# A change to a kernel

A Trainium2 kernel in Tile. Each change is traced through the code before it is run; then its result is given, and at the end why.

## The inputs

From the reference program:

~~~python
D_MODEL = 1024
BATCH = 1
SEQ = 256
DEPTH = 1
FOX_HEADS = 8
FOX_HEAD_DIM = 64
FOX_WIDTH = FOX_HEADS * FOX_HEAD_DIM
RET_HEADS = 4
RET_HEAD_DIM = 128
RET_WIDTH = RET_HEADS * RET_HEAD_DIM
MIX_WIDTH = FOX_WIDTH + RET_WIDTH
D_FF = 4 * D_MODEL
Q_BLOCK = 128
RET_CHUNK = 128
ROPE_BASE = 10000.0
EPS = 1e-6
N_MOD = 6
IN_COLS = 4 * FOX_WIDTH + FOX_HEADS + 4 * RET_WIDTH
DEPTH_2 = 2
NSA_HEADS = 8
NSA_KV_GROUPS = 2
NSA_HPG = NSA_HEADS // NSA_KV_GROUPS
NSA_HEAD_DIM = 64
NSA_WIDTH = NSA_HEADS * NSA_HEAD_DIM
NSA_KV_WIDTH = NSA_KV_GROUPS * NSA_HEAD_DIM
NSA_N_KV = 6
CMP_BLOCK = 32
CMP_STRIDE = 16
SEL_BLOCK = 64
SEL_TOP_N = 16
WINDOW = 512
NSA_QBLOCK = 64
POOL_WINDOWS = (2, 4, 8, 16)
POOL_GROUPS = len(POOL_WINDOWS)
POOL_WIDTH = D_MODEL - NSA_WIDTH
POOL_GROUP_DIM = POOL_WIDTH // POOL_GROUPS
A_IN = NSA_WIDTH + NSA_N_KV * NSA_KV_WIDTH + 3 * NSA_HEADS + POOL_WIDTH
GLA_HEADS = 4
GLA_KEY_WIDTH = D_MODEL // 2
GLA_VAL_WIDTH = D_MODEL
GLA_GATE_RANK = 16
def setup_inputs(seed=0):
    out = dict(first_inputs(seed))
    for name, value in second_inputs(seed + 1).items():
        if name != "x":
            out[name + "_2"] = value
    return out
def setup_inputs(seed=0):
    import zlib
    import numpy as np
    out = dict(_drawn_inputs(seed))
    spreads = {}
    factors = {'q_norm_gain': 8.0,
     'k_norm_gain': 8.0,
     'fox_out_gain': 8.0,
     'ret_out_gain': 7.239,
     'a_cmp_pos_2': 7.672,
     'a_cmp_b1_2': 54.69,
     'c_gate_b_2': 5.543}
    for name, (base, spread) in spreads.items():
        noise = np.random.default_rng([zlib.crc32(name.encode()), seed]).standard_normal(out[name].shape)
        drawn = base * np.exp(spread * noise) if base else spread * noise
        out[name] = __import__('jax').numpy.asarray(drawn.astype(out[name].dtype))
    for name, factor in factors.items():
        out[name] = (out[name] * factor).astype(out[name].dtype)
    return out
~~~

## The kernel

This version passes the check below. Parts that the changes do not touch are left out, as marked.

~~~python
import math
from contextlib import ExitStack
import numpy as np
import concourse.bass as bass
import concourse.tile as tile
from concourse import mybir
from concourse._compat import with_exitstack
F32 = mybir.dt.float32
F32R = mybir.dt.float32r
BF16 = mybir.dt.bfloat16
U8 = mybir.dt.uint8
AF = mybir.ActivationFunctionType
ALU = mybir.AluOpType
AX = mybir.AxisListType
PSUM = bass.MemoryType.PSUM
P = 128
D = 1024
KT = 8
ALPHA = 4 ** 0.25
EPS = 1e-6
LN_EPS = 1e-5
NEG = -1e30
UNIT = 1088
C_ID, C_TRI, C_ONE, C_BTRI, C_SUF, C_MASK, C_GLA = (128 * i for i in range(7))
C_CMPA = 896
C_CMPM = C_CMPA + 32
C_END = C_CMPM + 32
V_C = 0
V_BADA = V_C + 8
V_GMIX = V_BADA + 48
V_GQ = V_GMIX + 8
V_GK = V_GQ + 1
V_BF = V_GK + 1
V_LN = V_BF + 8
V_PSC = V_LN + 64
V_NG = V_PSC + 4
V_POS = V_NG + 8
V_B1 = V_POS + 32
V_END = V_B1 + 2
@with_exitstack
def net(ctx: ExitStack, tc: tile.TileContext, a: dict, out: bass.AP):
    nc = tc.nc
    nc.scalar.preload_act_table_set("natural_log_exp_and_others")
    one = ctx.enter_context(tc.tile_pool(name="one", bufs=1))
    wp = ctx.enter_context(tc.tile_pool(name="wp", bufs=1))
    sp = ctx.enter_context(tc.tile_pool(name="sp", bufs=1))
    ps = ctx.enter_context(tc.tile_pool(name="ps", bufs=1, space=PSUM))
    uid = [0]
    def nm(s):
        uid[0] += 1
        return f"{s}_{uid[0]}"
    def b4(dt=F32, s="b4"):
        return sp.tile([P, 1056], dt, tag="b4", bufs=10, name=nm(s))[:, :1024]
    def b2(dt=F32, s="b2"):
        return sp.tile([P, 512], dt, tag="b2", bufs=10, name=nm(s))
    def aug():
        return sp.tile([P, 1056], F32, tag="b4", bufs=10, name=nm("aug")).rearrange("p (j h n) -> p j h n", j=2, h=8)
    def sm(n, s="sm", dt=F32, p=P):
        return sp.tile([P, n], dt, tag="sm%d" % (32 if n <= 32 else 128), bufs=24 if n <= 32 else 5, name=nm(s))[:p]
    def xt(s="x"):
        return sp.tile([P, 1024], F32, tag="x", bufs=4, name=nm(s))
    def actT(s):
        return sp.tile([P, KT, 256], F32R, tag="actT", bufs=4, name=nm(s))
    def bankA(s="pa"):
        return ps.tile([P, 512], F32, tag="A", bufs=6, name=nm(s))
    def bankT(s="pt"):
        return ps.tile([P, 512], F32, tag="T", bufs=2, name=nm(s))
    V, S, G, T = nc.vector, nc.scalar, nc.gpsimd, nc.tensor
    def tt(o, x, y, op, e=None):
        (e or V).tensor_tensor(o, x, y, op=op)
    def mm(o, l, r, start, stop):
        T.matmul(o, l, r, start=start, stop=stop)
    def mm3(o, lhs, rhs, start, stop):
        (lh, ll), (rh, rl) = lhs, rhs
        mm(o, lh, rl, start, False)
        mm(o, ll, rh, False, False)
        mm(o, lh, rh, False, stop)
    cst = one.tile([P, C_END], F32, name="cst")
    vec = one.tile([P, V_END], F32, name="vec")
    xin = [xt("x0"), xt("x1")]
    nc.sync.dma_start(vec, a["vec"])
    for t in range(2):
        nc.sync.dma_start(xin[t], a["x"][t * P:(t + 1) * P, :])
    nc.sync.dma_start(cst, a["cst"])
    ident = cst[:, C_ID:C_ID + P]
    tri = cst[:, C_TRI:C_TRI + P]
    ones = cst[:, C_ONE:C_ONE + P]
    identb = one.tile([P, P], BF16, name="identb")
    maskb = one.tile([P, P], BF16, name="maskb")
    glam = one.tile([P, P], U8, name="glam")
    G.tensor_copy(identb, ident)
    G.tensor_copy(maskb, cst[:, C_MASK:C_MASK + P])
    G.tensor_copy(glam, cst[:, C_GLA:C_GLA + P])
    def load(src, n, ada=False):
        raw = wp.tile([P, 1024 if ada else UNIT], F32, tag="rada" if ada else "raw", bufs=2 if ada else 3, name=nm("raw"))
        nc.sync.dma_start(raw[:, :n], src)
        return raw[:, :n]
    def unit(src, n, e=None):
        raw = load(src, n)
        hi = wp.tile([P, UNIT], F32R, tag="wh", bufs=7, name=nm("wh"))[:, :n]
        lo = wp.tile([P, UNIT], F32R, tag="wl", bufs=7, name=nm("wl"))[:, :n]
        S.copy(hi, raw)
        tt(lo, raw, hi.bitcast(F32), ALU.subtract, e)
        return hi, lo
    def rstd(v, n):
        y = sm(n, "rs")
        w = sm(n, "rw")
        S.activation(w, v, AF.Ln)
        S.activation(y, w, AF.Exp, scale=-0.5)
        if n == 1:
            V.tensor_scalar(w, y, y, v, op0=ALU.mult, op1=ALU.mult)
        else:
            tt(w, y, y, ALU.mult)
            tt(w, w, v, ALU.mult)
        V.tensor_scalar(w, w, -0.5, 1.5, op0=ALU.mult, op1=ALU.add)
        r = sm(n, "rr")
        tt(r, y, w, ALU.mult)
        return r
    def bc(v, n):
        return v.unsqueeze(2).to_broadcast([v.shape[0], v.shape[1], n])
    def g3(x, k):
        return x.rearrange("p (k n) -> p k n", k=k)
    def transposes(src, n=4):
        pt = bankT()
        for i in range(n):
            T.transpose(pt[:, i * P:(i + 1) * P], src[:, i * P:(i + 1) * P], ident)
        return pt
    def split_T(src, t, hi, lo, g=None, b=None, k0=0, nk=8):
        for h in range(nk // 4):
            pt = g3(transposes(src[:, h * 512:(h + 1) * 512]), 4)
            ks = slice(k0 + 4 * h, k0 + 4 * h + 4)
            ho, lo_ = hi[:, ks, t * P:(t + 1) * P], lo[:, ks, t * P:(t + 1) * P]
            if g is None:
                S.copy(ho, pt)
                tt(lo_, pt, ho.bitcast(F32), ALU.subtract)
                continue
            h32 = g3(b2(s="h32"), 4)
            tt(h32, pt, bc(g[:, ks], P), ALU.mult)
            if b is not None:
                tt(h32, h32, bc(b[:, ks], P), ALU.add)
            S.copy(ho, h32)
            tt(lo_, h32, ho.bitcast(F32), ALU.subtract)
    def pair(hi, lo, k, t):
        return hi[:, k, t * P:(t + 1) * P], lo[:, k, t * P:(t + 1) * P]
    class Units:
        def __init__(self, src, idx, ncol, nk):
            self.src, self.idx, self.ncol, self.nk, self.got = src, idx, ncol, nk, {}
        def get(self, k):
            u = k // self.nk
            if u not in self.got:
                hi, lo = unit(self.src[self.idx + u, :, :self.nk * self.ncol], self.nk * self.ncol)
                self.got[u] = (g3(hi, self.nk), g3(lo, self.nk))
            hi, lo = self.got[u]
            return hi[:, k % self.nk], lo[:, k % self.nk]
    def proj_ts(h, us, t):
        acc = bankA("pj")
        for k in range(KT):
            mm3(acc[:, :us.ncol], pair(*h, k, t), us.get(k), k == 0, k == KT - 1)
        return acc
    def proj_ws(h, src, idx):
        acc = bankA("pw")
        for j in range(2):
            hi, lo = unit(src[idx + j, :, :1024], 1024)
            hi, lo = g3(hi, KT), g3(lo, KT)
            o = acc[:, j * 256:(j + 1) * 256]
            for k in range(KT):
                mm(o, hi[:, k], h[1][:, k], k == 0, False)
                mm(o, lo[:, k], h[0][:, k], False, False)
                mm(o, hi[:, k], h[0][:, k], False, k == KT - 1)
        return g3(acc, 2)
    cs = one.tile([P, 8], F32, name="cs")
    e8 = sm(8)
    S.activation(e8, vec[:, V_C:V_C + 8], AF.Exp, scale=-1.0)
    V.tensor_scalar(e8, e8, 1.0, None, op0=ALU.add)
    r8 = sm(8)
    V.reciprocal(r8, e8)
    tt(cs, vec[:, V_C:V_C + 8], r8, ALU.mult)
    modb = one.tile([P, 32], F32, name="modb")
    for i, j in enumerate((0, 1, 3, 4)):
        V.tensor_scalar(modb[:, i * 8:(i + 1) * 8], vec[:, V_BADA + j * 8:V_BADA + j * 8 + 8],
                        1.0 if j in (1, 4) else 0.0, None, op0=ALU.add)
    modc = one.tile([P, 32], F32, name="modc")
    def rms_scale(x, t):
        junk = b4(s="sq")
        ss = sm(1)
        S.activation(junk, x, AF.Square, accum_out=ss)
        v = sm(1)
        V.tensor_scalar(v, ss, 1.0 / D, EPS, op0=ALU.mult, op1=ALU.add)
        return rstd(v, 1)
    xnT = [b4(s="xnT") for _ in range(2)]
    for t in range(2):
        r = rms_scale(xin[t], t)
        xn = b4(s="xn")
        V.tensor_scalar(xn, xin[t], r, None, op0=ALU.mult)
        for h in range(2):
            pt = transposes(xn[:, h * 512:(h + 1) * 512])
            V.tensor_copy(xnT[t][:, h * 512:(h + 1) * 512], pt)
    hA = (actT("hAh"), actT("hAl"))
    ffw = one.tile([P, 64], F32, name="ffw")
    nc.sync.dma_start(ffw, a["w_ff"])
    accs = {}
    ffp = bankT("ffp")
    for kb in range(KT):
        raws = [load(a["w_ada_m"][kb, i], 1024, True) for i in range(2)]
        accA = sm(256, "ada")
        for k in range(KT):
            w = g3(raws[k // 4], 4)[:, k % 4]
            if k == 0:
                V.tensor_scalar(accA, w, cs[:, 0:1], None, op0=ALU.mult)
            else:
                V.scalar_tensor_tensor(accA, w, cs[:, k:k + 1], accA, op0=ALU.mult, op1=ALU.add)
        pm = bankT("pm")
# ... lines 213 to 215 left out
            tt(modc[:, j * 8 + kb:j * 8 + kb + 1], pm[:, j:j + 1], modb[:, j * 8 + kb:j * 8 + kb + 1], ALU.add)
        h32 = sm(256, "h32")
        for t in range(2):
            S.activation(h32[:, t * P:(t + 1) * P], xnT[t][:, kb * P:(kb + 1) * P], AF.Identity,
                         scale=modc[:, 8 + kb:9 + kb], bias=modc[:, kb:kb + 1])
        S.copy(hA[0][:, kb], h32)
        tt(hA[1][:, kb], h32, hA[0][:, kb].bitcast(F32), ALU.subtract)
        wa = unit(a["w_in_a"][kb, :, :1024], 1024, G)
        wb = unit(a["w_in_a"][kb, :, 1024:1536], 512)
        cols = [(w[0][:, c * 512:(c + 1) * 512], w[1][:, c * 512:(c + 1) * 512])
                for w, n in ((wa, 2), (wb, 1)) for c in range(n)]
        for t in range(2):
            for c in range(3):
                if kb == 0:
                    accs[t, c] = bankA("acc")
                mm3(accs[t, c], pair(*hA, kb, t), cols[c], kb == 0, kb == KT - 1)
            mm(ffp[:, t * 8:t * 8 + 8], h32[:, t * P:(t + 1) * P], ffw[:, kb * 8:kb * 8 + 8], kb == 0 and t == 0,
               kb == KT - 1 and t == 1)
    def ada_vec(i):
        acc = b4(s="ada")
        for k in range(KT):
            raw = load(a["w_ada_r"][i, k], 1024, True)
            if k == 0:
                V.tensor_scalar(acc, raw, cs[:, 0:1], None, op0=ALU.mult)
            else:
                V.scalar_tensor_tensor(acc, raw, cs[:, k:k + 1], acc, op0=ALU.mult, op1=ALU.add)
        return acc
    def gate_bc(i, j):
        acc = ada_vec(i)
        for h in range(2):
            row = b2(s="row")[0:1]
            nc.sync.dma_start(row, a["b_gate"][j:j + 1, h * 512:(h + 1) * 512])
            tt(acc[0:1, h * 512:(h + 1) * 512], acc[0:1, h * 512:(h + 1) * 512], row, ALU.add)
        g = b4(s="gate")
        for h in range(2):
            pt = bankT("pg")
            mm(pt, ones, acc[:, h * 512:(h + 1) * 512], True, True)
            S.copy(g[:, h * 512:(h + 1) * 512], pt)
        return g
    def mod_cols(i, j):
        acc = ada_vec(i)
        pt = bankT("pm")
        for k in range(KT):
            mm(pt[:, k:k + 1], acc[:, k * P:(k + 1) * P], ones[:, 0:1], True, True)
        tt(modc[:, j * 8:j * 8 + 8], pt[:, :8], modb[:, j * 8:j * 8 + 8], ALU.add)
    gq = one.tile([P, 1], F32, name="gq")
# ... lines 262 to 264 left out
    def fox_in(t):
        z = sm(8)
        tt(z, ffp[:, t * 8:t * 8 + 8], vec[:, V_BF:V_BF + 8], ALU.add)
        w = sm(8)
        S.activation(w, z, AF.Abs)
        S.activation(w, w, AF.Exp, scale=-1.0)
        S.activation(w, w, AF.Ln, bias=1.0)
        lf = one.tile([P, 8], F32, name=f"logf{t}")
        V.scalar_tensor_tensor(lf, z, 0.0, w, op0=ALU.min, op1=ALU.subtract)
        logf[t] = lf
        ss = sm(16)
        for j in range(2):
            sq = b2(s="sq")
            S.activation(sq, accs[t, j], AF.Square)
            V.tensor_reduce(ss[:, j * 8:j * 8 + 8], g3(sq, 8), axis=AX.X, op=ALU.add)
        v = sm(16)
        V.tensor_scalar(v, ss, 1.0 / 64, EPS, op0=ALU.mult, op1=ALU.add)
        r = rstd(v, 16)
        pc = bankT("cum")
        mm(pc[:, :8], tri, lf, True, t == 0)
        if t == 1:
            mm(pc[:, :8], ones, logf[0], False, True)
        res = aug()
        for j in range(2):
            x = res[:, j]
            G.memset(x[:, :, 64 + j], 1.0)
            if j == 0:
                V.tensor_copy(x[:, :, 65], pc[:, :8])
            else:
                V.tensor_scalar(x[:, :, 64], pc[:, :8], -1.0, None, op0=ALU.mult)
            tt(x[:, :, 0:64], g3(accs[t, j], 8), bc(r[:, j * 8:j * 8 + 8], 64), ALU.mult)
        fv[t] = b2(s="fv")
        S.copy(fv[t], accs[t, 2])
        for j, (d, g) in enumerate(((fqT, gq), (fkT, vec[:, V_GK:V_GK + 1]))):
            d[t] = b4(s="fT")
            for h in range(2):
                pt = bankT("fpt")
                for i in range(4):
                    T.transpose(pt[0:66, i * P:(i + 1) * P], res[:, j, 4 * h + i, :], ident)
                S.activation(d[t][0:66, h * 512:(h + 1) * 512], pt[0:66, :], AF.Identity, scale=g[0:66])
    mixed = (actT("mxh"), actT("mxl"))
    gmix = vec[:, V_GMIX:V_GMIX + 8]
    def sigmoid(src, s):
        o = b2(s=s)
        S.activation(o, src, AF.Exp, scale=-1.0)
        S.activation(o, o, AF.Ln, bias=1.0)
        S.activation(o, o, AF.Exp, scale=-1.0)
        return o
    def fox_core(t):
        nk = t + 1
        hb = 4 // nk
        rs = sm(8)
        o = bankA("fo")
        for b in range(8 // hb):
            lg = bankA("lg")
            lg4 = lg.rearrange("p (h k n) -> p h k n", h=hb, k=nk)
            for i in range(hb):
                h = b * hb + i
                for k in range(nk):
                    mm(lg4[:, i, k], fqT[t][0:66, h * P:(h + 1) * P], fkT[k][0:66, h * P:(h + 1) * P], i + k == 0, False)
            mm(lg4[:, :, t], identb, maskb[:, None, :].to_broadcast([P, hb, P]), False, True)
            nmx = sm(4)
            V.tensor_reduce(nmx[:, :hb], g3(lg, hb), axis=AX.X, op=ALU.max, negate=True)
            p = b2(s="p")
            for i in range(hb):
                h = b * hb + i
                S.activation(g3(p, hb)[:, i], g3(lg, hb)[:, i], AF.Exp, bias=nmx[:, i:i + 1],
                             accum_out=rs[:, h:h + 1])
            pt = transposes(p)
            pT = b2(s="pT")
            V.tensor_copy(pT, pt)
            for i in range(hb):
                h = b * hb + i
                for k in range(nk):
                    j = i * nk + k
                    mm(o[:, h * 64:(h + 1) * 64], pT[:, j * P:(j + 1) * P], fv[k][:, h * 64:(h + 1) * 64],
                       k == 0, k == t)
        ri = sm(8)
        V.reciprocal(ri, rs)
        sq = b2(s="sq")
        S.activation(sq, o, AF.Square)
        ss = sm(8)
        V.tensor_reduce(ss, g3(sq, 8), axis=AX.X, op=ALU.add)
        tt(ss, ss, ri, ALU.mult)
        tt(ss, ss, ri, ALU.mult)
        V.tensor_scalar(ss, ss, 1.0 / 64, EPS, op0=ALU.mult, op1=ALU.add)
        r = rstd(ss, 8)
        tt(r, r, ri, ALU.mult)
        fo = b2(s="fo")
        tt(g3(fo, 8), g3(o, 8), bc(r, 64), ALU.mult)
        return fo
    def fox_out(t, fo, fog):
        tt(fo, fo, sigmoid(fog, "sf"), ALU.mult)
        split_T(fo, t, *mixed, g=gmix, k0=0, nk=4)
    rope = b2(s="rope")
    nc.sync.dma_start(rope, a["rope"])
    dec = b4(s="dec")
    nc.sync.dma_start(dec, a["dec"])
    rT, rv = {}, {}
    def ret_rope(t, j, acc):
        cosf = rope[:, t * 256:t * 256 + P][:, None, :].to_broadcast([P, 4, P])
        sinf = rope[:, t * 256 + P:t * 256 + 2 * P]
        x = g3(acc, 4)
        o, w = b2(s="rp"), b2(s="rw")
        tt(g3(o, 4), x, cosf, ALU.mult)
        for h in range(2):
            d, s_ = slice(h * 64, h * 64 + 64), slice(64 - h * 64, 128 - h * 64)
            tt(g3(w, 4)[:, :, d], x[:, :, s_], sinf[:, d][:, None, :].to_broadcast([P, 4, 64]), ALU.mult)
        tt(o, o, w, ALU.add, G)
        pt = transposes(o)
        rT[t, j] = b2(s="rT")
        S.copy(rT[t, j], pt)
    def ret_core(t):
        sts = []
        for m in range(t + 1):
            st = bankA("st")
            for h in range(4):
                hs = slice(h * P, (h + 1) * P)
                mm(st[:, hs], rT[m, 1][:, hs], rT[t, 0][:, hs], True, True)
            sb = b2(s="st")
            tt(g3(sb, 4), g3(st, 4), g3(dec, 4)[:, :, (t - m) * P:(t - m + 1) * P], ALU.mult)
            sts.append(sb)
        o = bankA("ro")
        for h in range(4):
            hs = slice(h * P, (h + 1) * P)
            for m in range(t + 1):
                mm(o[:, hs], sts[m][:, hs], rv[m][:, hs], m == 0, m == t)
        return head_rms(o, 4, 1.0 / P, EPS)
    def head_rms(o, nh, inv, eps):
        sq = b2(s="sq")
        S.activation(sq, o, AF.Square)
        ss = sm(nh)
        V.tensor_reduce(ss, g3(sq, nh), axis=AX.X, op=ALU.add)
        V.tensor_scalar(ss, ss, inv, eps, op0=ALU.mult, op1=ALU.add)
        r = rstd(ss, nh)
        ro = b2(s="ro")
        tt(g3(ro, nh), g3(o, nh), bc(r, 512 // nh), ALU.mult)
        return ro
    def ret_out(t, ro, rg):
        s = sigmoid(rg, "sr")
        tt(s, s, rg, ALU.mult)
        tt(ro, ro, s, ALU.mult)
        split_T(ro, t, *mixed, g=gmix, k0=4, nk=4)
    for t in range(2):
        fox_in(t)
    grp = [Units(a["w_in_b"], 4 * i, 512, 2) for i in range(5)]
    fo, ro = {}, {}
    for j in range(2):
        for t in range(2):
            acc = proj_ts(hA, grp[j], t)
            ret_rope(t, j, acc)
        fo[j] = fox_core(j)
    for t in range(2):
        acc = proj_ts(hA, grp[2], t)
        rv[t] = b2(s="rv")
        S.copy(rv[t], acc)
    gm = gate_bc(0, 0)
    for t in range(2):
        ro[t] = ret_core(t)
    mod_cols(1, 2)
    mod_cols(2, 3)
    for t in range(2):
        fox_out(t, fo[t], proj_ts(hA, grp[3], t))
    for t in range(2):
        ret_out(t, ro[t], proj_ts(hA, grp[4], t))
    def out_part(src, m, ks):
        us = [unit(src[k], 1024) for k in ks]
        for t in range(2):
            acc = [bankA("wo") for _ in range(2)]
            for (hi, lo), k in zip(us, ks):
                for c in range(2):
                    cs_ = slice(c * 512, (c + 1) * 512)
                    mm3(acc[c], pair(*m, k, t), (hi[:, cs_], lo[:, cs_]), k == ks[0], k == ks[-1])
            yield t, acc
    def mlp(w1a, w1b, w2, h, done):
        NTS = 2
        LATE = 3
        uT = {}
        def relu2(src):
            r = b2(s="relu")
            S.activation(r, src, AF.Relu)
            u = b2(s="sq")
            tt(u, r, r, ALU.mult, G)
            return u
        for t in range(2):
            for p in range(NTS):
                if t == 0:
                    uT[p] = (b2(F32R, "uh"), b2(F32R, "ul"))
                    uT[p, "w"] = Units(w1a, 2 * p, 256, 4)
                acc = proj_ts(h, uT[p, "w"], t)
                r = sm(256, "ur")
                S.activation(r, acc[:, :256], AF.Relu)
                tt(r, r, r, ALU.mult, G)
                pt = g3(transposes(r, 2)[:, :256], 2)
                ho, lo = (g3(x, 2)[:, :, t * P:(t + 1) * P] for x in uT[p])
                S.copy(ho, pt)
                tt(lo, pt, ho.bitcast(F32), ALU.subtract)
        def m1(p):
            acc = proj_ws(h, w1b, 2 * (p - NTS))
            u = relu2(acc.rearrange("p a n -> p (a n)"))
            uT[p] = (b2(F32R, "uh"), b2(F32R, "ul"))
            S.copy(uT[p][0], u)
            tt(uT[p][1], u, uT[p][0].bitcast(F32), ALU.subtract)
        ws = {}
        acc = {}
        def m2(p, t):
            for j in range(2):
                f = 2 * p + j
                if f not in ws:
                    ws[f] = unit(w2[f], 1024)
                hi, lo = ws[f]
                sl = slice(j * 256 + t * P, j * 256 + (t + 1) * P)
                for c in range(2):
                    if (t, c) not in acc:
                        acc[t, c] = bankA("m2")
                    cs_ = slice(c * 512, (c + 1) * 512)
                    mm3(acc[t, c], (uT[p][0][:, sl], uT[p][1][:, sl]), (hi[:, cs_], lo[:, cs_]), f == 0, f == 31)
        for p in range(16):
            if p + 2 < 16 and p + 2 >= NTS:
                m1(p + 2)
            if p < 16 - LATE:
                for t in range(2):
                    m2(p, t)
        for t in range(2):
            for p in range(16 - LATE, 16):
                m2(p, t)
            done(t, (acc[t, 0], acc[t, 1]))
    x1 = [xt("x1a"), xt("x1b")]
    hB = (actT("hBh"), actT("hBl"))
    def add_gated(dst, x, banks, g):
        for c in range(2):
            cs_ = slice(c * 512, (c + 1) * 512)
            w = b2(s="ga")
            tt(w, banks[c], g[:, cs_], ALU.mult)
            tt(dst[:, cs_], w, x[:, cs_], ALU.add)
    for t, acc in out_part(a["w_out"], mixed, (0, 1, 2, 3)):
        add_gated(x1[t], xin[t], acc, gm)
    for t, acc in out_part(a["w_out"], mixed, (4, 5, 6, 7)):
        add_gated(x1[t], x1[t], acc, gm)
        r = rms_scale(x1[t], t)
        xn = b4(s="xn")
        V.tensor_scalar(xn, x1[t], r, None, op0=ALU.mult)
        split_T(xn, t, *hB, g=modc[:, 24:32], b=modc[:, 16:24])
    gf = gate_bc(3, 1)
    x2 = [xt("x2a"), xt("x2b")]
    hC = (actT("hCh"), actT("hCl"))
    def done1(t, banks):
        add_gated(x2[t], x1[t], banks, gf)
        split_T(x2[t], t, *hC)
    mlp(a["m1a"], a["m1b"], a["m1o"], hB, done1)
    def lnv(i):
        return vec[:, V_LN + i * 8:V_LN + i * 8 + 8]
    def ln_bc(i):
        r = []
        for j in range(2):
            x = b4(s="lnb")
            nc.sync.dma_start(x, a["ln_nat"][i + j].unsqueeze(0).to_broadcast([P, 1024]))
            r.append(x)
        return r
    def add_res(y, x, banks, alpha):
        for c in range(2):
            cs_ = slice(c * 512, (c + 1) * 512)
            V.scalar_tensor_tensor(y[:, cs_], x[:, cs_], alpha, banks[c], op0=ALU.mult, op1=ALU.add)
    def layer_norm(banks, x, alpha=ALPHA):
        y = b4(s="y")
        st = sm(12)
        add_res(y, x, banks, alpha)
        for c in range(2):
            cs_ = slice(c * 512, (c + 1) * 512)
            V.bn_stats(st[:, c * 6:c * 6 + 6], y[:, cs_])
        mv = sm(2)
        V.bn_aggr(mv, g3(st, 2))
        v = sm(1)
        V.tensor_scalar(v, mv[:, 1:2], LN_EPS, None, op0=ALU.add)
        r = rstd(v, 1)
        V.tensor_scalar(y, y, mv[:, 0:1], r, op0=ALU.subtract, op1=ALU.mult)
        return y
    def ln_step(t, banks, x, i, nat, h, x_new, alpha=ALPHA):
        z = layer_norm(banks, x, alpha)
        split_T(z, t, *h, g=lnv(i), b=lnv(i + 1))
        tt(x_new, z, nat[0], ALU.mult, G)
        tt(x_new, x_new, nat[1], ALU.add, G)
    nsu = [Units(a["a_in_ts"], 2 * i, n, 4) for i, n in ((0, 256), (1, 268), (2, 268))]
    mixB = (actT("nmh"), actT("nml"))
    vkv = [b2(s="vkv")[:, :256] for _ in range(2)]
    un = [b2(s="un") for _ in range(2)]
    gat = [one.tile([P, 24], F32, name=f"gat{t}") for t in range(2)]
    def nsa_v(t):
        S.copy(vkv[t], proj_ts(hC, nsu[0], t)[:, :256])
    def nsa_u0(t):
        acc = proj_ts(hC, nsu[1], t)
        S.activation(gat[t], acc[:, :24], AF.Exp, scale=-1.0)
        V.tensor_scalar(gat[t], gat[t], 1.0, None, op0=ALU.add)
        V.reciprocal(gat[t], gat[t])
        V.tensor_copy(un[t][:, 0:244], acc[:, 24:268])
    def nsa_u1(t):
        V.tensor_copy(un[t][:, 244:512], proj_ts(hC, nsu[2], t)[:, :268])
    for f in (nsa_v, nsa_u0, nsa_u1):
        f(0)
    cmpw = [b4(s="cw1") for _ in range(2)]
    for j in range(2):
        nc.sync.dma_start(cmpw[j], a["cmp_w1"][j])
    cw2 = one.tile([64, P], F32, name="cw2")
    nc.sync.dma_start(cw2, a["cmp_w2"])
    acc = proj_ws(hC, a["a_in_ws"], 0)
    stk = b4(s="stk").rearrange("p (k g n) -> p k g n", k=2, g=2)
    for g in range(2):
        src = acc[64 * g:64 * g + 64]
        S.copy(stk[0:64, :, g, :], src)
        V.tensor_copy(stk[64:128, :, g, 0:255], src[:, :, 1:256])
    acc = proj_ws(hC, a["a_in_ws"], 2)
    kTg = [b2(s="kTg") for _ in range(2)]
    for g in range(2):
        (S.copy if g == 0 else V.tensor_copy)(kTg[g][0:64], acc[64 * g:64 * g + 64].rearrange("p a n -> p (a n)"))
    qTn = [b4(s="qTn") for _ in range(2)]
    for b in range(2):
        acc = proj_ws(hC, a["a_in_ws"], 4 + 2 * b)
        for t in range(2):
            for par in range(2):
                src = acc[64 * par:64 * par + 64, :, t * P:(t + 1) * P]
                dst = qTn[t][0:64].rearrange("p (h n) -> p h n", h=8)[:, 4 * b + par:4 * b + par + 3:2]
                if par == 0:
                    S.activation(dst, src, AF.Identity, scale=0.125)
                else:
                    V.tensor_scalar(dst, src, 0.125, None, op0=ALU.mult)
    blk = b4(s="blk")[:, :960].rearrange("p (k l g i) -> p k l g i", k=2, l=16, g=2)
# ... lines 591 to 605 left out
    V.tensor_scalar(hw, hw, 0.044715, 1.0, op0=ALU.mult, op1=ALU.add)
    tt(hw, hw, hx, ALU.mult)
    S.activation(hw, hw, AF.Exp, scale=-2.0 * math.sqrt(2.0 / math.pi))
    V.tensor_scalar(hw, hw, 1.0, None, op0=ALU.add)
# ... lines 610 to 618 left out
    vcm = one.tile([15, P], F32, name="vcm")
    V.tensor_copy(vcm, pk[0:15, 64:192])
    def nsa_core(t):
# ... lines 622 to 631 left out
        V.tensor_reduce(mx, w3, axis=AX.X, op=ALU.max)
# ... lines 633 to 636 left out
        V.tensor_reduce(fc, w3, axis=AX.X, op=ALU.add)
# ... lines 638 to 642 left out
        for b in range(2):
            pt = bankT("pct")
            for i in range(4):
                T.transpose(pt[0:15, i * P:(i + 1) * P], w3[:, 4 * b + i, :], ident)
            S.copy(pcT[0:15, b * 512:(b + 1) * 512], pt[0:15, :])
        for g in range(2):
            o = bankA("no")
            oP = [o[64 * par:64 * par + 64, 0:256].rearrange("p (a n) -> p a n", a=2) for par in range(2)]
            for par in range(2):
                rhs = g3(pcT[0:15, g * 512:(g + 1) * 512], 4)[:, par:par + 3:2]
                mm(oP[par], vcm[:, g * 64:g * 64 + 64], rhs, True, False)
            pTs = [[b2(s="npT") for _ in range(nk)] for _ in range(2)]
            for i in range(0, 4, 2 // nk):
                hs = list(range(i, i + 2 // nk))
                lg = bankA("nl")
                lg5 = lg.rearrange("p (h b k n) -> p h b k n", h=len(hs), b=2, k=nk)
                for n, hh in enumerate(hs):
                    h = 4 * g + hh
                    rhs = g3(kTg[g][0:64], 2)[:, :, 0:nk * P]
                    mm(lg5[:, n].rearrange("p b k n -> p b (k n)"), qTn[t][0:64, h * P:(h + 1) * P], rhs, n == 0, False)
                md = lg5[:, :, :, t].rearrange("p h b n -> p (h b) n")
                mm(md, identb, maskb[:, None, :].to_broadcast([P, 2 * len(hs), P]), False, True)
                nm_ = sm(4)
                nb = 2 * len(hs)
                V.tensor_reduce(nm_[:, :nb], g3(lg, nb), axis=AX.X, op=ALU.max, negate=True)
                p = b2(s="np")
                rs = sm(4)
                for q in range(nb):
                    S.activation(g3(p, nb)[:, q], g3(lg, nb)[:, q], AF.Exp, bias=nm_[:, q:q + 1],
                                 accum_out=rs[:, q:q + 1])
                f = sm(4)
# ... lines 674 to 682 left out
                            pass
                for br in range(2):
                    for k in range(nk):
                        dst = g3(pTs[br][k], 4)[:, i:i + len(hs)]
                        (S.copy if (br + k) % 2 else V.tensor_copy)(dst, pt[:, :, br, k])
            for br in range(2):
                for k in range(nk):
                    for par in range(2):
                        rhs = g3(pTs[br][k], 4)[:, par:par + 3:2]
                        mm(oP[par], vkv[k][:, br * P + g * 64:br * P + g * 64 + 64], rhs, False, br == 1 and k == t)
            ho, lo = (m[:, 2 * g:2 * g + 2, t * P:(t + 1) * P] for m in mixB)
            src = g3(o[:, 0:256], 2)
            S.copy(ho, src)
            tt(lo, src, ho.bitcast(F32), ALU.subtract)
    for f in (nsa_v, nsa_u0, nsa_u1):
        f(1)
    for t in range(2):
        nsa_core(t)
    poA, poB = b4(s="poA"), b2(s="poB")
    nc.sync.dma_start(poA, a["poolc"][:, 0:1024])
    nc.sync.dma_start(poB, a["poolc"][:, 1024:1536])
    pw = b2(s="pw")
    nc.sync.dma_start(pw, a["pool_w"])
    for g in range(4):
        gs = slice(g * P, (g + 1) * P)
        pr = bankA("pr")
        mm(pr[:, 0:P], un[0][:, gs], poA[:, g * 256:g * 256 + P], True, True)
        mm(pr[:, P:256], un[0][:, gs], poA[:, g * 256 + P:g * 256 + 256], True, False)
        mm(pr[:, P:256], un[1][:, gs], poB[:, gs], False, True)
        rT_ = sm(256, "prT")
        V.tensor_copy(rT_, pr[:, :256])
        py = bankA("py")
        mm(py[:, :256], pw[:, gs], rT_, True, True)
        sc_ = vec[:, V_PSC + g:V_PSC + g + 1]
        S.activation(mixB[0][:, 4 + g], py[:, :256], AF.Identity, scale=sc_)
        V.scalar_tensor_tensor(mixB[1][:, 4 + g], py[:, :256], sc_, mixB[0][:, 4 + g].bitcast(F32),
                               op0=ALU.mult, op1=ALU.subtract)
    x3 = [xt("x3a"), xt("x3b")]
    hD = (actT("hDh"), actT("hDl"))
    for t, acc in out_part(a["a_out"], mixB, (4, 5, 6, 7)):
        add_res(x3[t], x2[t], acc, ALPHA)
    nat = ln_bc(0)
    for t, acc in out_part(a["a_out"], mixB, (0, 1, 2, 3)):
        ln_step(t, acc, x3[t], 0, nat, hD, x3[t], 1.0)
    x4 = [xt("x4a"), xt("x4b")]
    hE = (actT("hEh"), actT("hEl"))
    nat2 = ln_bc(2)
    mlp(a["m2a"], a["m2b"], a["m2o"], hD, lambda t, b: ln_step(t, b, x3[t], 2, nat2, hE, x4[t]))
    gw2 = b2(s="gw2")
    nc.sync.dma_start(gw2[0:17], a["gla_w2"])
    mixC = (actT("gmh"), actT("gml"))
    gv_u = [Units(a["c_in_v0"], 0, 272, 4), Units(a["c_in_v1"], 0, 512, 2), Units(a["c_in_v2"], 0, 256, 4)]
    vt = [b4(s="vt") for _ in range(2)]
    loga, E, Ei, kuE, bl = {}, {}, {}, {}, {}
    def gla_a(t):
        acc = proj_ts(hE, gv_u[0], t)
        av = sm(16)
        V.tensor_copy(av, acc[:, 0:16])
        S.copy(vt[t][:, 0:256], acc[:, 16:272])
        pt = bankT("pa")
        T.transpose(pt[0:16, 0:P], av, ident)
        aT = sm(P, "aT", p=17)
        G.memset(aT, 1.0)
        V.tensor_copy(aT[0:16], pt[0:16, 0:P])
        z = bankA("gz")
        mm(z, aT, gw2[0:17], True, True)
        w = b2(s="gw")
# ... lines 750 to 752 left out
        V.scalar_tensor_tensor(w, z, 0.0, w, op0=ALU.min, op1=ALU.subtract)
        loga[t] = w
        pb = bankA("gb")
        for h in range(4):
            hs = slice(h * P, (h + 1) * P)
# ... lines 758 to 767 left out
    def gla_v(t, i):
        c0, n = ((256, 512), (768, 256))[i - 1]
        acc = proj_ts(hE, gv_u[i], t)
        (S.copy if i == 1 else V.tensor_copy)(vt[t][:, c0:c0 + n], acc[:, :n])
    gla_a(0)
    gla_v(0, 1)
# ... lines 774 to 781 left out
    for b in range(2):
        acc = proj_ws(hE, a["c_in_k"], 2 * b)
        for t in range(2):
            src = acc[:, :, t * P:(t + 1) * P]
# ... lines 786 to 788 left out
        S.copy(g3(kT0, 4)[:, 2 * b:2 * b + 2], acc[:, :, 0:P])
    sf = bankA("sf")
    mm(sf, cst[:, C_SUF:C_SUF + P], loga[0], True, True)
    sfe = b2(s="sfe")
# ... lines 793 to 796 left out
    for b in range(2):
        pst = bankA("pst")
        for i in range(2):
            h = 2 * b + i
            mm(pst[:, i * 256:(i + 1) * 256], ks[:, h * P:(h + 1) * P], vt[0][:, h * 256:(h + 1) * 256], True, True)
        S.copy(state[:, b * 512:(b + 1) * 512], pst)
    for b in range(2):
        acc = proj_ws(hE, a["c_in_q"], 2 * b)
        for t in range(2):
            hs = slice(2 * b, 2 * b + 2)
            V.scalar_tensor_tensor(g3(qtT[t], 4)[:, hs], acc[:, :, t * P:(t + 1) * P], P ** -0.5, g3(E[t], 4)[:, hs],
                                   op0=ALU.mult, op1=ALU.mult)
    go = {}
    def gla_core(t):
        pa = bankA("att")
        po = bankT("off")
        for h in range(4):
            hs = slice(h * P, (h + 1) * P)
            mm(pa[:, hs], ktT[t][:, hs], qtT[t][:, hs], True, True)
            mm(po[0:64, h * 64:h * 64 + 64], kuT[t][:, h * 64:h * 64 + 64], qtT[t][:, h * P + 64:(h + 1) * P],
               True, True)
        at = b2(s="at")
        G.memset(at, 0.0)
        V.copy_predicated(g3(at, 4), glam[:, None, :].to_broadcast([P, 4, P]), g3(pa, 4))
        S.copy(g3(at[0:64], 4)[:, :, 64:128], g3(po[0:64, 0:256], 4))
        if t == 1:
            qx = b2(s="qx")
            G.tensor_copy(g3(qx, 4)[:, :, 0:64], g3(qtT[1], 4)[:, :, 0:64])
            tt(g3(qx, 4)[:, :, 64:128], g3(qtT[1], 4)[:, :, 64:128],
               g3(E[1], 4)[:, :, 63:64].to_broadcast([P, 4, 64]), ALU.mult)
        res = []
        for b in range(2):
            o = bankA("go")
            for i in range(2):
                h = 2 * b + i
                os_ = slice(i * 256, (i + 1) * 256)
                mm(o[:, os_], at[:, h * P:(h + 1) * P], vt[t][:, h * 256:(h + 1) * 256], True, t == 0)
                if t == 1:
                    mm(o[:, os_], qx[:, h * P:(h + 1) * P], state[:, h * 256:(h + 1) * 256], False, True)
            res.append(head_rms(o, 2, 1.0 / 256, LN_EPS))
        return res
    for t in range(2):
        go[t] = gla_core(t)
    ru = [Units(a["c_in_r"], 4 * i, 512, 2) for i in range(2)]
    for b in range(2):
        for t in range(2):
            acc = proj_ts(hE, ru[b], t)
            s = sigmoid(acc, "gs")
            tt(s, s, acc, ALU.mult)
            tt(s, s, go[t][b], ALU.mult)
            split_T(s, t, *mixC, g=vec[:, V_NG:V_NG + 8], k0=4 * b, nk=4)
    x5 = [xt("x5a"), xt("x5b")]
    hF = (actT("hFh"), actT("hFl"))
    for t, acc in out_part(a["c_out"], mixC, (0, 1, 2, 3)):
        add_res(x5[t], x4[t], acc, ALPHA)
    nat = ln_bc(4)
    for t, acc in out_part(a["c_out"], mixC, (4, 5, 6, 7)):
        ln_step(t, acc, x5[t], 4, nat, hF, x5[t], 1.0)
    natF = ln_bc(6)
    def final(t, banks):
        z = layer_norm(banks, x5[t])
        for c in range(2):
            cs_ = slice(c * 512, (c + 1) * 512)
            tt(z[:, cs_], z[:, cs_], natF[0][:, cs_], ALU.mult)
            tt(z[:, cs_], z[:, cs_], natF[1][:, cs_], ALU.add)
            nc.sync.dma_start(out[t * P:(t + 1) * P, cs_], z[:, cs_])
    mlp(a["m3a"], a["m3b"], a["m3o"], hF, final)
def _constants():
    f = np.float32
    j = np.arange(P)
    c = np.zeros((P, C_END), f)
    c[:, C_ID:C_ID + P] = np.eye(P)
    c[:, C_TRI:C_TRI + P] = j[:, None] <= j[None, :]
    c[:, C_ONE:C_ONE + P] = 1.0
    same = (j[:, None] // 64) == (j[None, :] // 64)
# ... lines 872 to 883 left out
    rope = np.concatenate([cos, cos, -sin, sin], 1).reshape(2, P, 256).transpose(1, 0, 2).reshape(P, 512)
    lg = np.log(1.0 - 2.0 ** (-5.0 - np.arange(4)))
    diff = (np.arange(256)[None, :] - j[:, None]).astype(np.float64)
    dec = np.where(diff[:, None, :] >= 0, np.exp(np.maximum(diff, 0)[:, None, :] * lg[None, :, None]), 0.0) * P ** -0.5
    A = np.zeros((4, 256, 256))
    for g, w in enumerate((2, 4, 8, 16)):
# ... lines 890 to 892 left out
    AT = A.transpose(2, 0, 1)
    pool = np.concatenate([AT[:P].reshape(P, 1024), AT[P:, :, P:].reshape(P, 512)], 1)
    return c, rope.astype(f), dec.reshape(P, 1024).astype(f), pool.astype(f)
def _arrays(i):
    f = np.float32
    A = np.ascontiguousarray
    i = {k: np.asarray(v) for k, v in i.items()}
    c, rope, dec, pool = _constants()
    def cols(v, n):
        return v.reshape(n, P).T
    def ts(w, nk):
        n = w.shape[1]
        return w.reshape(KT // nk, nk, P, n).transpose(0, 2, 1, 3).reshape(KT // nk, P, nk * n)
    def ws(w):
        n = w.shape[1] // P
        return w.reshape(KT, P, n, P).transpose(2, 1, 0, 3).reshape(n, P, 1024)
    def pad(us):
        m = max(u.shape[2] for u in us)
        return np.concatenate([np.pad(u, ((0, 0), (0, 0), (0, m - u.shape[2]))) for u in us], 0)
    v = np.zeros((P, V_END), f)
    v[:, V_C:V_C + 8] = cols(i["c"][0], 8)
# ... lines 914 to 924 left out
    v[:, V_NG:V_NG + 8] = np.tile(cols(i["c_norm_g_2"][0], 2), (1, 4))
# ... lines 926 to 968 left out
def kernel(**inputs):
# ... lines 970 to 973 left out
    for name, x in _arrays(inputs).items():
        arrays[f"in_{name}_dram"] = x
        aps[name] = nc.dram_tensor(f"in_{name}_dram", x.shape, F32, kind="ExternalInput").ap()
    out = nc.dram_tensor("out_0_dram", (256, D), F32, kind="ExternalOutput").ap()
    with tile.TileContext(nc) as tc:
        net(tc, aps, out)
    r = _run(nc, [arrays], core_ids=[0])
    return r.results[0]["out_0_dram"].reshape(1, 256, D)
~~~

## The check

Each version is built for the chip and then run in the instruction-level simulator with its race detector on. The run must end, and the outputs must be finite and agree with the reference within bounds. A version can fail by a data race, a semaphore race, a deadlock, NaN or inf, wrong values, a read of memory that it has not written, or a refusal by the build. The simulator fills memory that was never written with NaN and refuses most reads of bytes that still belong to an earlier tile. Tile gives a tile its slot at its first write; tiles of one tag take their slots in the order in which the code first writes them, while other ready work may be reordered; a deadlock over slots is found when the kernel is built.

## Change 1, to the kernel above

~~~diff
--- before.py
+++ after.py
@@ -62,7 +62,9 @@
     def actT(s):
         return sp.tile([P, KT, 256], F32R, tag="actT", bufs=4, name=nm(s))
     def bankA(s="pa"):
-        return ps.tile([P, 512], F32, tag="A", bufs=6, name=nm(s))
+        return ps.tile([P, 512], F32, tag="A", bufs=4, name=nm(s))
+    def bankL(s="pl"):
+        return ps.tile([P, 512], F32, tag="L", bufs=2, name=nm(s))
     def bankT(s="pt"):
         return ps.tile([P, 512], F32, tag="T", bufs=2, name=nm(s))
     V, S, G, T = nc.vector, nc.scalar, nc.gpsimd, nc.tensor
@@ -152,13 +154,13 @@
                 self.got[u] = (g3(hi, self.nk), g3(lo, self.nk))
             hi, lo = self.got[u]
             return hi[:, k % self.nk], lo[:, k % self.nk]
-    def proj_ts(h, us, t):
-        acc = bankA("pj")
+    def proj_ts(h, us, t, bank=bankA):
+        acc = bank("pj")
         for k in range(KT):
             mm3(acc[:, :us.ncol], pair(*h, k, t), us.get(k), k == 0, k == KT - 1)
         return acc
-    def proj_ws(h, src, idx):
-        acc = bankA("pw")
+    def proj_ws(h, src, idx, bank=bankA):
+        acc = bank("pw")
         for j in range(2):
             hi, lo = unit(src[idx + j, :, :1024], 1024)
             hi, lo = g3(hi, KT), g3(lo, KT)
@@ -227,7 +229,7 @@
         for t in range(2):
             for c in range(3):
                 if kb == 0:
-                    accs[t, c] = bankA("acc")
+                    accs[t, c] = bankA("acc") if c < 2 else bankL("acc")
                 mm3(accs[t, c], pair(*hA, kb, t), cols[c], kb == 0, kb == KT - 1)
             mm(ffp[:, t * 8:t * 8 + 8], h32[:, t * P:(t + 1) * P], ffw[:, kb * 8:kb * 8 + 8], kb == 0 and t == 0,
                kb == KT - 1 and t == 1)
@@ -316,7 +318,7 @@
         rs = sm(8)
         o = bankA("fo")
         for b in range(8 // hb):
-            lg = bankA("lg")
+            lg = bankL("lg")
             lg4 = lg.rearrange("p (h k n) -> p h k n", h=hb, k=nk)
             for i in range(hb):
                 h = b * hb + i
@@ -377,7 +379,7 @@
     def ret_core(t):
         sts = []
         for m in range(t + 1):
-            st = bankA("st")
+            st = bankL("st")
             for h in range(4):
                 hs = slice(h * P, (h + 1) * P)
                 mm(st[:, hs], rT[m, 1][:, hs], rT[t, 0][:, hs], True, True)
@@ -409,11 +411,11 @@
         fox_in(t)
     grp = [Units(a["w_in_b"], 4 * i, 512, 2) for i in range(5)]
     fo, ro = {}, {}
+    for t in range(2):
+        fo[t] = fox_core(t)
     for j in range(2):
         for t in range(2):
-            acc = proj_ts(hA, grp[j], t)
-            ret_rope(t, j, acc)
-        fo[j] = fox_core(j)
+            ret_rope(t, j, proj_ts(hA, grp[j], t))
     for t in range(2):
         acc = proj_ts(hA, grp[2], t)
         rv[t] = b2(s="rv")
@@ -451,7 +453,7 @@
                 if t == 0:
                     uT[p] = (b2(F32R, "uh"), b2(F32R, "ul"))
                     uT[p, "w"] = Units(w1a, 2 * p, 256, 4)
-                acc = proj_ts(h, uT[p, "w"], t)
+                acc = proj_ts(h, uT[p, "w"], t, bankL)
                 r = sm(256, "ur")
                 S.activation(r, acc[:, :256], AF.Relu)
                 tt(r, r, r, ALU.mult, G)
@@ -460,7 +462,7 @@
                 S.copy(ho, pt)
                 tt(lo, pt, ho.bitcast(F32), ALU.subtract)
         def m1(p):
-            acc = proj_ws(h, w1b, 2 * (p - NTS))
+            acc = proj_ws(h, w1b, 2 * (p - NTS), bankL)
             u = relu2(acc.rearrange("p a n -> p (a n)"))
             uT[p] = (b2(F32R, "uh"), b2(F32R, "ul"))
             S.copy(uT[p][0], u)
@@ -559,8 +561,9 @@
         V.tensor_copy(un[t][:, 0:244], acc[:, 24:268])
     def nsa_u1(t):
         V.tensor_copy(un[t][:, 244:512], proj_ts(hC, nsu[2], t)[:, :268])
-    for f in (nsa_v, nsa_u0, nsa_u1):
-        f(0)
+    for t in range(2):
+        nsa_v(t)
+        nsa_u0(t)
     cmpw = [b4(s="cw1") for _ in range(2)]
     for j in range(2):
         nc.sync.dma_start(cmpw[j], a["cmp_w1"][j])
@@ -654,7 +657,7 @@
             pTs = [[b2(s="npT") for _ in range(nk)] for _ in range(2)]
             for i in range(0, 4, 2 // nk):
                 hs = list(range(i, i + 2 // nk))
-                lg = bankA("nl")
+                lg = bankL("nl")
                 lg5 = lg.rearrange("p (h b k n) -> p h b k n", h=len(hs), b=2, k=nk)
                 for n, hh in enumerate(hs):
                     h = 4 * g + hh
@@ -694,10 +697,10 @@
             src = g3(o[:, 0:256], 2)
             S.copy(ho, src)
             tt(lo, src, ho.bitcast(F32), ALU.subtract)
-    for f in (nsa_v, nsa_u0, nsa_u1):
-        f(1)
     for t in range(2):
         nsa_core(t)
+    for t in range(2):
+        nsa_u1(t)
     poA, poB = b4(s="poA"), b2(s="poB")
     nc.sync.dma_start(poA, a["poolc"][:, 0:1024])
     nc.sync.dma_start(poB, a["poolc"][:, 1024:1536])
@@ -808,7 +811,7 @@
                                    op0=ALU.mult, op1=ALU.mult)
     go = {}
     def gla_core(t):
-        pa = bankA("att")
+        pa = bankL("att")
         po = bankT("off")
         for h in range(4):
             hs = slice(h * P, (h + 1) * P)
~~~

### Trace

1. Hunks in order.
   - `bankA` goes from `bufs=6` to `bufs=4`, and `bankL` is new with tag "L", `bufs=2`. Tag T stays at 2.
   - `proj_ts` and `proj_ws` gain `bank=bankA`.
   - `accs[t, 2]` moves to L.
   - fox `lg`, `ret_core`'s `st`, nsa `lg` ("nl") and gla `pa` ("att") move to L.
   - `fox_core(0)` and `fox_core(1)` now run before all `ret_rope` calls.
   - The mlp's `proj_ts` and `m1` use L.
   - `nsa_v` and `nsa_u0` run for both t early, and `nsa_u1` runs for both t after `nsa_core`.

2. PSUM space. Every bank tile is [P, 512] F32, 2048 bytes, one bank. The sum is 4 + 2 + 2 = 8 banks of 2 KiB, and 8 exist. No SBUF tag changes.

3. Do the six accumulators of the kb loop fit? At kb = 0 the first writes are t=0: A, A, L and t=1: A, A, L. That gives A = 4 of 4 and L = 2 of 2. T holds `ffp` plus one `pm` at a time. The printed loop has no other bank request, at kb = 0, 3 or 7. `fox_in(t)` reads `accs[t, 0..2]` and uses only `bankT`. The fifth A tile and the third L tile come after it, so they wait on reads that need neither tag. `fox_in` itself needs T for `cum` and `fpt` while `ffp` is held for t=1. One rotating T slot serves, since each `pt` or `pc` is read before the next is needed.

4. `fox_core(0)`: nk=1, hb=4, two blocks. `o` takes one A slot at its first `mm(o[...])`. `lg` takes an L slot freed by `S.copy(fv[0], accs[0, 2])`. For t=1, hb=2, four blocks: `lg` alternates over the two L slots, and each is freed by its `S.activation(... Exp ...)`. No L tile waits on `o`'s release. The accumulation into `o` runs k=0 (start), then k=1 for one head before the next head's start. TensorE completes matmuls in program order, so a later start clears bits of finished columns only.

5. Who writes what `fox_core` now reads earlier? `fqT`, `fkT` and `fv` come from both `fox_in` calls, which precede it. Nothing in it reads `rT` or `rope`, so the move crosses no data edge.

6. b2 slots (10) around the move. During `fox_core(1)`: rope, fv0, fv1, fo0, plus p, pT and the neighbouring block's or sq and fo, at most about 8. During `ret_rope`: rope, fo0, fo1, rT up to 4, o, w = 9. After `rv`: fo0, fo1, four rT, two rv = 8 with rope released. In `ret_core(0)`: `sb` is the ninth. Its score matmul frees rT[0,0], so with `sq` and `ro` the count is at most 10. In `ret_core(1)`: fo 2, rT 3, rv 2, ro0 = 8, two `sb` = 10 at most, and `sq` follows the release of rT. That fits, and this stretch has the same contents as before the move. The earlier part is lighter, because fv dies before the rT tiles arrive.

7. b4 slots (10) there: dec, four fT, then `res` pairs. The fT tiles now die before `gate_bc`, no later than before.

8. `ret_core` with L: t=1 asks for two `st`, each read by its own `tt(g3(sb, 4), ...)`. Even without early release, two fit. `o` is an A tile.

9. mlp. A holds `acc[0,0], acc[0,1], acc[1,0], acc[1,1]` = 4 of 4 from f=0 to f=31. Does anything inside ask for a fifth A? The first part's `proj_ts(..., bankL)` is L; `m1`'s `proj_ws(..., bankL)` is L; `transposes` is T. At p=0, `m1(2)` precedes `m2(0, t)`. At p=7, `m1(9)` needs an L slot freed by `relu2`'s Relu, which waits on nothing in A. At p=13, `m1(15)` is the last. `done(0)` frees two A banks through `add_gated` or `add_res`, and its `split_T` uses T. The next A user comes only after `done(1)` in code order. No cycle forms.

10. Other A users against 4. `out_part` holds two per t, consumed at the yield. Printed `nsa_core` holds `no`, with `nl` in L. `pool` holds pr and py. `gla_a` holds pj, gz and gb in sequence. `gla_core` holds `go`, with `att` in L and `off` in T. None printed needs more than 4. Parts of `nsa_core`, `gla_a` and the compression block are left out, so any bank requests there cannot be counted.

11. New early work: `nsa_v(0), nsa_u0(0), nsa_v(1), nsa_u0(1)`. wh and wl hold nsu[0]'s two units and nsu[1]'s two, 4 of 7, and all die after t=1. Formerly three Units (six units) spanned the compression. Now nsu[2] is loaded at `nsa_u1(0)` and kept for `nsa_u1(1)`: 2 of 7. Both `vkv` are written before `nsa_core(0)`, and both `gat[t]` are in `one` under their own names.

12. Is `un` read before it is complete? `nsa_u0` writes 0:244 and `nsa_u1` writes 244:512, a length of 268 matching nsu[2]. The first printed read is `mm(pr[:, 0:P], un[0][:, gs], ...)`, after both `nsa_u1` calls. g=1 covers 128:256 and crosses 244, but both writes precede it. Closed.

13. actT (4) with `hC` living longer. `nsa_core(0)` first writes `mixB` while `hC` is still needed by `nsa_u1`. Live: hC 2 + mixB 2 = 4; hB died in the mlp. `hD` is first written in `ln_step`, after `proj_ts(hC, nsu[2], 1)`, so hC's slots free without waiting on hD. This would deadlock only with a fifth actT tile, and none is written in between.

14. b2 around nsa. First-write order is now vkv0, un0, vkv1, un1, kTg0, kTg1: six live through compression, where there were four. Four slots remain for that block's temporaries. Some of its lines are left out, so their demand is not visible. Within `nsa_core` the printed resident set is the same six as before. A naive peak for t=1, g=0 adds four `npT` and one `np`, giving 11 against 10. The six residents, those five tiles and their order are the same before and after the diff. The passing version therefore shows that this naive count overstates something, perhaps in the left-out lines, and the change adds no tile to it. `nsa_u1` writes no new b2 tile.

15. Engine legality. L banks are read by ScalarE and VectorE and written by TensorE, and `copy_predicated` reads `pa` as its one PSUM tensor. In `relu2` the GpSimd multiply reads SBUF `r`. No GpSimd access to PSUM is added.

16. Weighing. No certain fault appears. The riskiest new arrangement is A at exactly 4 held through the mlp, closed by `acc = proj_ws(h, w1b, 2 * (p - NTS), bankL)`. Next is `hC` outliving the first write of `mixB`, closed by 2 + 2 = 4. The remaining doubt is the b2 demand of left-out lines with two more tiles resident, which would be a slot deadlock. The forecast is a pass.

Verdict before the run: it passes the check (chance of passing: 85 in 100).

### Result

The version deadlocked.

~~~text
DeadlockException: Deadlock detected!
Tile nl_869_4343 (needed by I-4344, InstMatmult from kernel.py::74) is waiting for a slot of tag 'L' of pool 'ps' (bufs=2); all of that tag's slots are held by nl_857_4299, nl_863_4321.
Tile np_859_4304 (needed by I-4306, InstActivation from kernel.py::674) is waiting for a slot of tag 'b2' of pool 'sp' (bufs=10); all of that tag's slots are held by kTg_777_3892, kTg_778_3893, npT_847_4273, npT_848_4274, npT_849_4275, npT_850_4276, un_742_3621, un_743_3622, vkv_740_3619, vkv_741_3620.
Tile wh_959_4698 (needed by I-4700, InstTensorCopy from kernel.py::104) is waiting for a slot of tag 'wh' of pool 'wp' (bufs=7); all of that tag's slots are held by wh_932_4596, wh_935_4602, wh_938_4608, wh_941_4614, wh_950_4680, wh_953_4686, wh_956_4692.
Tile raw_1007_4894 (needed by I-4895, InstDMACopy from kernel.py::98) is waiting for a slot of tag 'raw' of pool 'wp' (bufs=3); all of that tag's slots are held by raw_958_4696, raw_996_4847, raw_999_4865.
If the tiles on a line above must be live at the same time, raise bufs= for their tag or give some of them another tag.
  line 981, in kernel: with tile.TileContext(nc) as tc:
~~~

## Trying a fix

Tag "b2" is full: two `vkv`, two `un`, two `kTg` and the four `npT` of `nsa_core(1)` at g=0 make 10, and np_859, the second block's `p`, is the eleventh. Step 14 counted 11 but dismissed it. The slot could come from `kTg[0]`, whose last reader is the fourth block's matmul into nl_869. With `lg` in the six A banks that matmul could run ahead. The change's `lg = bankL("nl")` leaves two slots, held by nl_857 and nl_863; nl_857 waits for np_859 to evacuate it, which closes the cycle. The wh and raw lines are later weights queued behind it. A repair must supply one b2 slot without that run-ahead. Each `vkv` uses only 256 of 512 columns, so both fit one tile, costing no space and keeping L.

~~~diff
--- before.py
+++ after.py
@@ -549,5 +549,6 @@
     nsu = [Units(a["a_in_ts"], 2 * i, n, 4) for i, n in ((0, 256), (1, 268), (2, 268))]
     mixB = (actT("nmh"), actT("nml"))
-    vkv = [b2(s="vkv")[:, :256] for _ in range(2)]
+    vkb = b2(s="vkv")
+    vkv = [vkb[:, t * 256:(t + 1) * 256] for t in range(2)]
     un = [b2(s="un") for _ in range(2)]
     gat = [one.tile([P, 24], F32, name=f"gat{t}") for t in range(2)]
~~~

Residents fall to five; with four `npT` and one `np` the peak at g=0 is exactly 10. Each `np` is released by its transposes, so blocks proceed with two L banks. At g=1 `kTg[0]` is gone, giving one spare. The two `vkv` halves are disjoint and already had overlapping lifetimes. The remaining risk is a later slot shortage with only four A banks in the left-out GLA lines, hidden until now. Chance of passing: 82 in 100.

The patched version passed the check.

The patched version passed in the simulator and was not run on a chip. The pass confirms that one b2 slot was enough. The transposes by which the try releases each `np` are in the lines left out; the message agrees, since no `np` is among the ten b2 holders. The patch cures the fault for the check, adds no space and keeps every line of the change; its two halves merely share one release. "A repair must supply one b2 slot without that run-ahead" is too strong: `bankA("nl")` likely fits too, as one `no` and three `nl` fill four banks.

## Why change 1 failed

The try had the cause right. The rule comes from the message and Tile's slot behaviour: a slot is held until its tile's last reader has finished, so a tag that is one tile over its count works only if that reader can run ahead. Before the change, one `no` and even all four score banks took only five of six A slots, so `kTg[0]` could leave early and 5 + 4 + 1 = 10 fitted.

On a chip. The build stops while the instructions are being ordered, so no program exists and nothing reaches a chip.

The trace in hindsight. Step 14 went wrong. It reached the fatal sum, "giving 11 against 10", and set it aside because "the six residents, those five tiles and their order are the same before and after the diff". It assumed that the left-out lines might explain the count, without asking which printed tile could leave early. `rhs = g3(kTg[g][0:64], 2)` shows that `kTg[0]` dies at the fourth `nl` of g=0 in `nsa_core(1)`. The first `nl` leaves through its own `np`, so the other three have to be in flight together where `bankL` has two.

Step 10 checked only tag A ("with `nl` in L") and never asked how many `nl` have to be in flight. Step 16 wrongly found that "No certain fault appears". It kept a b2 doubt, but about two more tiles in left-out lines, and the cycle closes on printed tiles in `nsa_core(1)`. The patched version takes the sum itself down to ten, so it no longer matters how far the score matmuls run ahead.

To carry over. When a change leaves a group of tiles fewer slots, by a lower `bufs=` or by a move to a smaller tag, recount the other tags that fitted only because an instruction writing those tiles could run ahead and release an operand. A sum of 11 against 10 in code that passed means finding the tile that leaves early and checking that its last reader can still issue.
